# One hybrid SSD and differential-attention block with a top-4 mixture-of-experts layer

A Trainium2 kernel in Tile, and a series of changes to it. Each change is traced through the code, then its result is given.

The trunk projects the normalised input with split float32r matmuls, runs the SSD and attention branches, gates and mixes them, and leaves the residual rows in SBUF. A router picks four of 32 experts per token and ranks the tokens of each expert in `posm`. The expert loop handles 32 experts in groups of four: `gather_group` collects tokens into `w1` through the one-hot `oh`, `ups` and `downs` run 32-token parts into `yrow`, and `combine` adds them into four PSUM accumulators through `pgb`. Expert weights stream through a ring of 19 SBUF pages of 8 KiB, 12 pages per expert, refilled by `follow` from the SP queue. Tracked reads and writes, tag slots and `tc.manual_schedule` order the engines, and `tc.If` on the token counts chooses how many parts run.

## The inputs

The reference program's inputs, by name, type and shape:

~~~text
x: float32 [1, 256, 1024]
meta_tokens: float32 [16, 1024]
ln_in_g: float32 [1024]
ln_in_b: float32 [1024]
w_in: float32 [1, 1024, 8208]
b_gate: float32 [1, 2048]
conv_w: float32 [1, 4, 2048]
conv_b: float32 [1, 2048]
dt_bias: float32 [1, 16]
a_log: float32 [1, 16]
d_skip: float32 [1, 16]
ssd_norm_w: float32 [1, 1024]
w_ssd_out: float32 [1, 1024, 1024]
lam_q1: float32 [1, 64]
lam_k1: float32 [1, 64]
lam_q2: float32 [1, 64]
lam_k2: float32 [1, 64]
subln_w: float32 [1, 128]
w_da_out: float32 [1, 1024, 1024]
w_out: float32 [1, 1024, 1024]
ln1_g: float32 [1, 1024]
ln1_b: float32 [1, 1024]
w_router: float32 [1, 1024, 32]
b_router: float32 [1, 32]
w_gate_up: float32 [1, 32, 1024, 2048]
b_gate_up: float32 [1, 32, 2048]
w_down: float32 [1, 32, 1024, 1024]
b_down: float32 [1, 32, 1024]
ln2_g: float32 [1, 1024]
ln2_b: float32 [1, 1024]
~~~

## The kernel

This version passes the check below. Parts that the changes do not touch are left out, as marked.

~~~python
import math
from contextlib import ExitStack
import concourse.bass as bass
import concourse.tile as tile
from concourse import mybir
from concourse.masks import make_identity
from concourse._compat import with_exitstack
F32 = mybir.dt.float32
F32R = mybir.dt.float32r
BF = mybir.dt.bfloat16
I32 = mybir.dt.int32
U32 = mybir.dt.uint32
AF = mybir.ActivationFunctionType
ALU = mybir.AluOpType
AX = mybir.AxisListType
ET = mybir.EngineType
PSUM = bass.MemoryType.PSUM
D = 1024
KD = D // 128
NM = 16
NB = 2
S = 256
T = NM + S
HS = 16
PH = 64
GR = 4
NH = 8
NE = 32
TOPK = 4
LN_EPS = 1e-5
RMS_EPS = 1e-6
ALPHA = 2.0 ** 0.25
LAM0 = 0.8 - 0.6 * math.exp(-0.0)
O_Z = 0
O_X = 1024
O_DT = 3072
O_Q = 3088
O_K = O_Q + 1024
O_V = O_K + 1024
O_G = O_V + 1024
# ... lines 41 to 48 left out
):
    nc = tc.nc
    V, A, G, TE = nc.vector, nc.scalar, nc.gpsimd, nc.tensor
    cp = ctx.enter_context(tc.tile_pool(name="cp", bufs=1))
    pg = ctx.enter_context(tc.tile_pool(name="pg", bufs=1))
    wk = ctx.enter_context(tc.tile_pool(name="wk", bufs=2))
    ps = ctx.enter_context(tc.tile_pool(name="ps", bufs=1, space=PSUM))
    def page(i, shape, dt, name):
        return pg.tile([128] + list(shape), dt, tag=i if isinstance(i, str) else f"pg{i}", name=name)
    def pj(shape, name):
        return ps.tile(shape, F32, tag="pj", name=name, bufs=4)
    def ax(shape, name):
        axn[0] += 1
        return ps.tile(shape, F32, tag=("ax", "pd")[axn[0] % 2 if front[0] else 0], name=name, bufs=2)
    axn, front = [0], [True]
    def row_bc(ap, n):
        return ap.to_broadcast([128, n])
# ... lines 66 to 68 left out
    def small(shape):
        n = math.prod(shape[1:])
        t = fc[0:shape[0], fcn[0]:fcn[0] + n]
        fcn[0] += n
        assert fcn[0] <= 2 * D
        if len(shape) == 3:
            t = t.rearrange("p (a b) -> p a b", a=shape[1])
        return t
    def scratch(*slots):
        w2n[0] += 1
        return w2[:, slots[w2n[0] % len(slots)], :]
    ident = cp.tile([128, 128], F32, name="ident")
# ... lines 81 to 89 left out
    m1r = cp.tile([128, 128], F32R, name="m1r", tag="m1")
    A.copy(m1r, m1f)
    trib = cp.tile([128, 2, 128], BF, name="trib", tag="tri")
# ... lines 93 to 95 left out
    iota0 = cp.tile([128, NE], F32, name="iota0")
    G.iota(iota0, pattern=[[1, NE]], base=0, channel_multiplier=0, allow_small_or_imprecise_dtypes=True)
    eye4 = cp.tile([128, NE], F32, name="eye4")
# ... lines 99 to 101 left out
    grp4 = cp.tile([128, 4], F32, name="grp4")
# ... lines 103 to 105 left out
    iota = cp.tile([128, 128], F32, name="iota")
    G.iota(iota, pattern=[[1, 128]], base=1, channel_multiplier=0, allow_small_or_imprecise_dtypes=True)
    def rsqrt(v, n, rows=128, name="r"):
        t = wk.tile([128, 16], F32, tag="rs_t", name=name + "t")[:rows, :n]
        r = wk.tile([128, 16], F32, tag="rs_r", name=name + "r", bufs=3)[:rows, :n]
# ... lines 111 to 123 left out
    def rsqrt_act(v, n, name, between=None):
        t = wk.tile([128, 16], F32, tag="rs_t", name=name + "t")[:, :n]
        r = wk.tile([128, 16], F32, tag="rs_r", name=name + "r", bufs=3)[:, :n]
        A.activation(t, v, AF.Sqrt)
        if between:
            between()
        V.reciprocal(r, t)
        V.tensor_mul(t, r, r)
        V.tensor_mul(t, t, v)
        V.tensor_scalar(r, r, -0.5, None, ALU.mult)
        V.scalar_tensor_tensor(r, t, -3.0, r, ALU.add, ALU.mult)
        return r
    def mm3(p, wh, wl, xh, xl, k, first, last):
        TE.matmul(p, wh, xh, start=first, stop=False)
        TE.matmul(p, wh, xl, start=False, stop=False)
        TE.matmul(p, wl, xh, start=False, stop=last)
    state = {"raw": 0, "half": 0}
    def fetch(src, name, at=None):
        i = state["raw"]
        state["raw"] += 1
        raw = page((0, 1, 6)[i % 3] if at is None else at, [src.shape[1], src.shape[2]], F32, f"wr_{name}")
        nc.sync.dma_start(raw, src)
        return raw, name
    def split_part(raw, name, s, E):
        h = raw.shape[1] // 2
        i = state["half"]
        state["half"] += 1
        hl = page(3 + i % 3, [2, h, raw.shape[2]], F32R, f"wh_{name}_{s}")
        r = raw[:, s * h:(s + 1) * h, :]
        A.copy(hl[:, 0], r)
        E.tensor_sub(hl[:, 1], r, hl[:, 0].bitcast(F32))
        return hl
    def stage(src, name, pool=False, at=None, raw=None):
        raw = raw or fetch(src, name, at)
        return [split_part(*raw, s, G if pool and s else V) for s in range(2)]
    def row(hl, k, cs):
        n = hl[0].shape[2]
        return hl[k // n][:, 0, k % n, cs], hl[k // n][:, 1, k % n, cs]
    def w_cols(w, c0):
        return w[0, :, c0:c0 + 256].rearrange("(k p) c -> p k c", p=128)
    def proj_t(w, c0, xh, xl, lo_t, n, evac, name, pool=False, acc_ps=None, parts=None):
        hl = parts or stage(w_cols(w, c0), name, pool)
        p = [(acc_ps or pj)([128, n], f"{name}_{j}") for j in range(2)]
        for k in range(KD):
            for j in range(2):
                mm3(p[j], *row(hl, k, slice(j * 128, (j + 1) * 128)),
                    xh[:, k, lo_t:lo_t + n], xl[:, k, lo_t:lo_t + n], k, k == 0, k == KD - 1)
        for j in range(2):
            evac(j, p[j])
    xt = page(7, [NB, D], F32, "xt")
    mt = page(15, [D], F32, "mt")[:NM]
    NV = 64 + 16 + 16 + 8 + 1
# ... lines 176 to 184 left out
    lamv = cp.tile([1, 4, 64], F32, name="lamv", tag="pb")
    gb = page(16, [2, D], F32, "gb0")
    hh = cp.tile([128, NB, D], F32, name="hh", tag="hh")
    hTh = pg.tile([128, KD, T], F32R, tag="d1", name="hTh")
    hTl = pg.tile([128, KD, T], F32R, tag="d2", name="hTl")
    hm = mt
    def rows(v):
        return v.rearrange("(t p) -> t p", p=128)
    early = {}
    with tc.manual_schedule(engines={ET.SP, ET.PE, ET.DVE, ET.Activation, ET.Pool}):
# ... lines 195 to 217 left out
        mv3 = wk.tile([128, 3, 2], F32, tag="mv3", name="mv3", bufs=1)
        V.memset(mv3[:, 2, :], 1.0)
        ve3 = wk.tile([128, 3], F32, tag="ve3", name="ve3", bufs=1)
        for b in (0, 2, 1):
            src, nr = (xt[:, b, :], 128) if b < 2 else (mt, NM)
            sb_ = wk.tile([128, 2, 6], F32, tag="bst", name=f"bst{b}", bufs=3)[:nr]
# ... lines 224 to 239 left out
        p4 = [ps.tile([128, T], F32, tag="pd", name=f"xbc4_{j}", bufs=2) for j in range(2)]
        def turn_in(k):
            p = hp[k] = pj([128, T], f"hT{k}")
            TE.transpose(p[:, 0:NM], hm[:, k * 128:(k + 1) * 128], ident[:NM, :NM])
            for b in range(NB):
                TE.transpose(p[:, NM + b * 128:NM + (b + 1) * 128], hh[:, b, k * 128:(k + 1) * 128], ident)
        def scale_in(k):
            f, p = w2[:, k % 4, 0:T], hp[k]
            if k % 2:
                A.activation(f, p, AF.Identity, bias=vT3[:, 8 + k:9 + k], scale=vT3[:, k:k + 1])
            else:
                V.tensor_scalar(f, p, vT3[:, k:k + 1], vT3[:, 8 + k:9 + k], ALU.mult, ALU.add)
        def split_in(k):
            f = w2[:, k % 4, 0:T]
            A.copy(hTh[:, k, :], f)
            V.tensor_sub(hTl[:, k, :], f, hTh[:, k, :].bitcast(F32))
        def front4(k):
            for j in range(2):
                mm3(p4[j], *row(hl4, k, slice(j * 128, (j + 1) * 128)), hTh[:, k, :], hTl[:, k, :],
                    k, k == 0, k == KD - 1)
        LAG = 3
# ... lines 261 to 286 left out
        vT2 = cp.tile([128, 16], F32, name="vT2")
# ... lines 288 to 306 left out
    bct = pg.tile([128, 8, T], F32, tag="d4", name="bct")
    xst = pg.tile([128, 8, T], F32, tag="d5", name="xst")
    def xbc_chunk(cc):
        dst = (xst, 2 * cc) if cc < 4 else (bct, 2 * cc - 8)
        d = dst[0][:, dst[1]:dst[1] + 2, :]
        def evac(j, p):
            t = 2 * cc + j
            o = d[:, j, :]
            A.activation(o, p, AF.Identity, bias=vT[:, 64 + t:65 + t], scale=vT[:, 48 + t:49 + t])
            for s in range(1, 4):
                wc = vT[:, (3 - s) * 16 + t:(3 - s) * 16 + t + 1]
                V.scalar_tensor_tensor(o[:, s:], p[:, :T - s], wc, o[:, s:], ALU.mult, ALU.add)
# ... lines 319 to 324 left out
        e = wk.tile([128, 2, T], F32, tag="sil", name=f"sil{cc}")
# ... lines 326 to 328 left out
    def z_chunk(cc):
        hl = stage(w_cols(w_in, O_Z + cc * 256), f"z{cc}")
        ps_ = [pj([128, 256], f"z{cc}_{b}") for b in range(NB)]
        for k in range(KD):
            for b in range(NB):
                sl = slice(NM + b * 128, NM + (b + 1) * 128)
                mm3(ps_[b], hTh[:, k, sl], hTl[:, k, sl], *row(hl, k, slice(0, 256)), k, k == 0, k == KD - 1)
        for b in range(NB):
            p = ps_[b]
            o = sz[:, b, cc * 256:(cc + 1) * 256]
            A.activation(o, p, AF.Tanh, scale=0.5)
            V.scalar_tensor_tensor(o, o, 1.0, p, ALU.add, ALU.mult)
    SS = {}
    def ssd_am(c):
        for nm, a in (("h", avh), ("l", avl)):
            t = page({"h": 7, "l": 8}[nm], [16, 128], F32R, f"am{nm}{c}")
            SS["am" + nm, c] = t
            G.tensor_tensor(t, triu[:, None, :].to_broadcast([128, 16, 128]),
                            a.bitcast(F32)[:, 1 + c, :, None].to_broadcast([128, 16, 128]), ALU.mult)
# ... lines 348 to 360 left out
    def ssd_cb(c):
        p = ax([128, GR, 128], f"cb_ps{c}")
        sl = slice(NM + c * 128, NM + (c + 1) * 128)
        for g in range(GR):
            TE.matmul(p[:, g, :], bct[:, g, sl], bct[:, 4 + g, sl], start=True, stop=True)
        t = scratch(c).rearrange("p (g s) -> p g s", g=GR)
        V.tensor_tensor(t, p, triu[:, None, :].to_broadcast([128, GR, 128]), ALU.mult)
        SS["cb", c] = t
# ... lines 369 to 439 left out
    def ssd_norm(c):
        y = SS["y"][:, c, :]
        G.tensor_mul(y, y, sz[:, c, :])
        sq = sqt
        st = wk.tile([128, 4], F32, tag="sst", name=f"sst{c}")
        for g in range(GR):
            A.activation(sq, y[:, g * 256:(g + 1) * 256], AF.Square, accum_out=st[:, g:g + 1])
        V.tensor_scalar(st, st, 1.0 / 256.0, 4.0 * RMS_EPS, ALU.mult, ALU.add)
        r = rsqrt(st, 4, name=f"sn{c}")
        y4 = y.rearrange("p (g e) -> p g e", e=256)
        V.tensor_tensor(y4, y4, r[:, :, None].to_broadcast([128, 4, 256]), ALU.mult)
    def ssd_yT():
        yh = page(11, [KD, S], F32R, "yTh")
        yl = page(10, [KD, S], F32R, "yTl")
        for k in range(KD):
            p = ax([128, S], f"yT{k}")
            for c in range(NB):
                TE.transpose(p[:, c * 128:(c + 1) * 128], SS["y"][:, c, k * 128:(k + 1) * 128], ident)
            nw = vT[:, 96 + k:97 + k]
            A.activation(yh[:, k, :], p, AF.Identity, scale=nw)
            V.scalar_tensor_tensor(yl[:, k, :], p, nw, yh[:, k, :].bitcast(F32), ALU.mult, ALU.subtract)
        SS["yT"] = (yh, yl)
    AT = {}
    def k_chunk(cc):
        if cc == 0:
            AT["k"] = pg.tile([128, NH, T], F32, tag="d5", name="kT")
        def evac(j, p):
            A.copy(AT["k"][:, 2 * cc + j, :], p)
        proj_t(w_in, O_K + cc * 256, hTh, hTl, 0, T, evac, f"k{cc}")
# ... lines 469 to 475 left out
        def evac(j, p):
            hd = (2 * cc + j) % 4
            A.copy(t[0:64, hd, :, 0:64], p[0:64].rearrange("p (c q) -> p c q", q=64))
            A.copy(t[64:128, hd, :, 64:128], p[64:128].rearrange("p (c q) -> p c q", q=64))
        proj_t(w_in, O_Q + cc * 256, hTh, hTl, NM, S, evac, f"q{cc}")
    def v_chunk(cc):
# ... lines 482 to 486 left out
        vt = wk.tile([128, 2, T], F32, tag="sil", name=f"vT{cc}")
        def evac(j, p):
            A.copy(vt[:, j, :], p)
# ... lines 490 to 500 left out
    KE = [NM + 64, NM + 128, NM + 192, NM + 256]
    PO = [0, 128, 272, 528]
    PWID = 800
    def att_init():
        pt = page(12, [2, 1024], F32, "pbuf")
        AT["p"] = pt
        for i in range(2):
            G.memset(pt[:, i, KE[0]:128], 0.0)
            G.memset(pt[:, i, PO[2] + KE[2]:PO[2] + 256], 0.0)
        V.memset(AT["wx"][:, 0:2, :, 0:64], 0.0)
        AT["o"] = page(13, [NB, NH, 128], F32, "oda")
        AT["oss"] = small([128, NH, NB])
    def att_scores(h):
# ... lines 514 to 523 left out
        mx = wk.tile([128, 4], F32, tag="mx", name=f"mx{h}")
# ... lines 525 to 527 left out
        sm = wk.tile([128, 4], F32, tag="sm", name=f"sm{h}")
# ... lines 529 to 532 left out
    def att_out(h):
# ... lines 534 to 536 left out
        sd = wk.tile([128, 4, 64], F32, tag="sd", name=f"sd{h}")
        V.tensor_tensor(sd, eye2[:, None, :].to_broadcast([128, 4, 64]),
                        sm[:, :, None].to_broadcast([128, 4, 64]), ALU.mult)
        wp = ax([128, 512], f"wT_ps{h}")
        for c in range(4):
            TE.matmul(wp[:, c * 64:(c + 1) * 64], pt[:, PO[c]:PO[c] + 128], sd[:, c, :], start=True, stop=True)
        for c in (2, 3):
            TE.matmul(wp[:, 128 + c * 64:192 + c * 64], pt[:, PO[c] + 128:PO[c] + 256], sd[:, c, :],
                      start=True, stop=True)
        TE.matmul(wp[0:NM, 384:448], pt[:, PO[1] + 128:PO[1] + 144], sd[:, 1, :], start=True, stop=True)
        TE.matmul(wp[0:NM, 448:512], pt[:, PO[3] + 256:PO[3] + 272], sd[:, 3, :], start=True, stop=True)
        wt = scratch(0, 1, 2, 3)
        A.copy(wt[:, 0:384], wp[:, 0:384])
        wx = AT["wx"][:, h % 2]
        A.copy(wx[:, :, 64:128], wp[0:NM, 384:512].rearrange("p (a q) -> p a q", q=64))
        op = ax([128, 2, 128], f"o_ps{h}")
        v, v2 = AT["v"], AT["v2"]
        hs = slice(h * 128, (h + 1) * 128)
        TE.matmul(op[:, 0, :], wt[:, 0:128], v[:, 0, hs], start=True, stop=False)
        TE.matmul(op[:, 0, :], wx[:, 0, :], v[0:NM, 1, hs], start=False, stop=True)
# ... lines 557 to 561 left out
        for b in range(NB):
            A.activation(sq[:, 0:128], op[:, b, :], AF.Square, accum_out=AT["oss"][:, h, b:b + 1])
    def att_norm(hf):
        if hf == 0:
            AT["oh"] = page(10, [KD, S], F32R, "oTh")
            AT["ol"] = page(11, [KD, S], F32R, "oTl")
        hs = slice(hf * 4, (hf + 1) * 4)
        t = wk.tile([128, 4, NB], F32, tag="ont", name=f"ont{hf}")
        V.tensor_scalar(t, AT["oss"][:, hs, :], 1.0 / 128.0, RMS_EPS, ALU.mult, ALU.add)
# ... lines 571 to 574 left out
        for h in range(hf * 4, hf * 4 + 4):
            p = ax([128, S], f"oT{h}")
            for b in range(NB):
                TE.transpose(p[:, b * 128:(b + 1) * 128], AT["o"][:, b, h, :], ident)
            A.activation(AT["oh"][:, h, :], p, AF.Identity, scale=sub8)
            V.scalar_tensor_tensor(AT["ol"][:, h, :], p, sub8, AT["oh"][:, h, :].bitcast(F32),
                                   ALU.mult, ALU.subtract)
    GT = {}
    gd = page("acc", [KD, S], F32, "gd")
    def gate_chunk(cc):
        if cc == 0:
            GT["s"] = page(15, [KD, S], F32, "gs")
        def evac(j, p):
            t = 2 * cc + j
            o = GT["s"][:, t, :] if t < 8 else gd[:, t - 8, :]
            A.activation(o, p, AF.Tanh, bias=nbg[:, t:t + 1], scale=0.5)
        proj_t(w_in, O_G + cc * 256, hTh, hTl, NM, S, evac, f"g{cc}")
    def ssd_out(cc):
        def evac(j, p):
            o = GT["s"][:, 2 * cc + j, :]
            V.scalar_tensor_tensor(o, o, 1.0, p, ALU.add, ALU.mult)
        proj_t(w_ssd_out, cc * 256, *SS["yT"], 0, S, evac, f"so{cc}")
    MG = {}
    def da_out(cc):
# ... lines 599 to 601 left out
        def evac(j, p):
            t = 2 * cc + j
            o = gd[:, t, :]
            V.scalar_tensor_tensor(o, o, 1.0, p, ALU.add, ALU.mult)
            V.tensor_add(o, o, GT["s"][:, t, :])
            A.copy(MG["h"][:, t, :], o)
            V.tensor_sub(MG["l"][:, t, :], o, MG["h"][:, t, :].bitcast(F32))
        proj_t(w_da_out, cc * 256, AT["oh"], AT["ol"], 0, S, evac, f"do{cc}", acc_ps=ax)
    mix = []
    def mix_chunk(cc):
        if cc == 0:
            for b in range(NB):
                for n in range(2):
                    mix.append(pj([128, 512], f"mix{b}{n}"))
        hl = stage(w_out[0, cc * 256:(cc + 1) * 256, :].rearrange("(a p) c -> p a c", p=128), f"wo{cc}",
                       at=None)
# ... lines 618 to 620 left out
        for a, b, n in abn:
            k = 2 * cc + a
            sl = slice(b * 128, (b + 1) * 128)
            mm3(mix[2 * b + n], MG["h"][:, k, sl], MG["l"][:, k, sl], *row(hl, a, slice(n * 512, (n + 1) * 512)),
                k, k == 0, k == KD - 1)
    xbc_chunk(4)
# ... lines 627 to 658 left out
    avh = cp.tile([128, 3, 16], F32R, name="avh")
    avl = cp.tile([128, 3, 16], F32R, name="avl")
# ... lines 661 to 724 left out
    gb1 = pg.tile([128, 2, D], F32, tag="d2", name="gb1")
    nc.gpsimd.dma_start(gb1[:, 0, :], row_bc(ln1_g, D))
    nc.gpsimd.dma_start(gb1[:, 1, :], row_bc(ln1_b, D))
    wr = wk.tile([128, KD, NE], F32, tag="sd", name="wr")
    nc.gpsimd.dma_start(wr, w_router[0].rearrange("(k p) e -> p k e", p=128))
    br = cp.tile([128, NE], F32, name="br")
# ... lines 731 to 734 left out
    bgt = [wk.tile([96, D], BF, tag="sil", name=f"bgt{i}") for i in range(2)]
    for i in range(2):
        r_, o_ = bgr[:, i * D:(i + 1) * D], bgt[i]
        A.copy(o_, r_)
        V.tensor_sub(r_, r_, o_)
        for q in (1, 2):
            A.copy(o_[32 * q:32 * q + 32], r_[32 * q:32 * q + 32])
        V.tensor_sub(r_[64:96], r_[64:96], o_[64:96])
        A.copy(o_[64:96], r_[64:96])
    sel = cp.tile([96, NE], BF, name="sel")
    V.tensor_add(sel, ident[:96, 0:32], ident[:96, 32:64])
    V.tensor_add(sel, sel, ident[:96, 64:96])
    for cc in range(4):
        da_out(cc)
# ... lines 749 to 751 left out
    wrg = cp.tile([128, KD, NE], F32, tag="pb", name="wrg")
    V.tensor_tensor(wrg, wr, vT2[:, 0:8, None].to_broadcast([128, KD, NE]), ALU.mult)
    h1T = pg.tile([128, KD, S], F32, tag="d1", name="h1T")
# ... lines 755 to 757 left out
    mv1 = wk.tile([128, 3, 2], F32, tag="mv3", name="mv1", bufs=1)[:, 0:NB]
    ve1 = wk.tile([128, 3], F32, tag="ve3", name="ve1", bufs=1)[:, 0:NB]
    lg = cp.tile([128, NB, NE], F32, name="lg")
    gt = cp.tile([128, NB, NE], F32, name="gt")
    cgb = gt
    lsc = wk.tile([128, 2], F32, tag="lsc", name="lsc", bufs=1)
    t8 = cp.tile([128, NB, 8], F32, name="t8")
    i8 = cp.tile([128, NB, 8], U32, name="i8")
    lsb = wk.tile([128, S], F32, tag="sd", name="lsb")
    bs1 = [wk.tile([128, 2, 6], F32, tag="bst", name=f"l1st{b}", bufs=3) for b in range(NB)]
    def residual(b, n):
        o = hh[:, b, n * 512:(n + 1) * 512]
        V.scalar_tensor_tensor(o, o, 2.0 * ALPHA, mix[2 * b + n], ALU.mult, ALU.add)
        V.bn_stats(bs1[b][:, n, :], o)
    def turn_res(b, q):
        p = pj([128, 4, 128], f"h1T{b}{q}")
        for j in range(4):
            k = 4 * q + j
            TE.transpose(p[:, j, :], hh[:, b, k * 128:(k + 1) * 128], ident)
        A.copy(h1T[:, 4 * q:4 * q + 4, b * 128:(b + 1) * 128], p)
    def logits(b, q):
        bs_ = slice(b * 128, (b + 1) * 128)
        for j in range(4):
            TE.matmul(lps[32 * j:32 * j + 32, bs_], wrg[:, 4 * q + j, :], h1T[:, 4 * q + j, bs_],
                      start=q == 0, stop=q == 1)
    with tc.manual_schedule(engines={ET.PE, ET.DVE, ET.Activation}):
        mix_chunk(3)
        A.activation(ve1, ident[:, 0:NB], AF.Sqrt)
        residual(0, 0)
        residual(0, 1)
# ... lines 788 to 791 left out
        for i, y_ in enumerate((8, 0)):
            for k in range(KD):
                q = 32 * (k % 4)
                TE.matmul(lps[q:q + 32, S + i:S + i + 1], wr[:, k, :], vT2[:, y_ + k:y_ + k + 1],
                          start=k < 4, stop=k >= 4)
        A.copy(lsc[:, 0:1], lps[:, S:S + 1])
        A.activation(lsc[:, 1:2], lps[:, S + 1:S + 2], AF.Copy, scale=-1.0)
        turn_res(1, 0)
# ... lines 800 to 810 left out
        r1 = rsqrt_act(ve1, NB, "r1")
        A.copy(lsb[:, 0:128], lps[:, 0:128])
        logits(1, 1)
        A.copy(lsb[:, 128:256], lps[:, 128:256])
        for b in range(NB):
            TE.matmul(lgp[:, b, :], lsb[:, b * 128:(b + 1) * 128], eye4, start=True, stop=True)
        for b in range(NB):
            V.scalar_tensor_tensor(lg[:, b, :], cgb[:, 1, :], mv1[:, b, 0:1], lgp[:, b, :], ALU.mult, ALU.add)
        V.scalar_tensor_tensor(ve1, mv1[:, :, 0], -1.0, r1, ALU.mult, ALU.mult)
        for b in range(NB):
            V.scalar_tensor_tensor(lg[:, b, :], lg[:, b, :], r1[:, b:b + 1], cgb[:, 0, :], ALU.mult, ALU.add)
        for b in range(NB):
            A.activation(h1[:, b, :], h1[:, b, :], AF.Identity, bias=ve1[:, b:b + 1], scale=r1[:, b:b + 1])
        for b in range(NB):
            V.max(t8[:, b, :], lg[:, b, :])
        for b in range(NB):
            V.max_index(i8[:, b, :], t8[:, b, :], lg[:, b, :])
        eq = cp.tile([128, NB, TOPK, NE], F32, tag="pb", name="eq")
        for b in range(NB):
            V.tensor_tensor(eq[:, b], iota0[:, None, :].to_broadcast([128, TOPK, NE]),
                            i8[:, b, 0:TOPK, None].to_broadcast([128, TOPK, NE]), ALU.is_equal)
    maskb = cp.tile([128, NB, NE], BF, name="maskb")
    with nc.allow_low_precision(reason="sums of at most one 1"):
        V.tensor_reduce(maskb, eq.rearrange("p b j e -> p b e j"), AX.X, ALU.add)
    pos = ax([128, NB, NE], "pos")
    TE.matmul(pos[:, 0, :], strib, maskb[:, 0, :], start=True, stop=True)
    TE.matmul(pos[:, 1, :], onesb, maskb[:, 0, :], start=True, stop=False)
    TE.matmul(pos[:, 1, :], strib, maskb[:, 1, :], start=False, stop=True)
    cnp = ax([1, NE], "cnp")
    TE.matmul(cnp, onesb[:, 0:1], maskb[:, 0, :], start=True, stop=False)
    TE.matmul(cnp, onesb[:, 0:1], maskb[:, 1, :], start=False, stop=True)
    posm = cp.tile([128, NB, NE], F32, name="posm")
    V.scalar_tensor_tensor(posm, pos, 1.0, maskb, ALU.add, ALU.mult)
    cnt = cp.tile([1, NE], I32, name="cnt")
    V.tensor_copy(cnt, cnp)
    cmf = cp.tile([1, 1], F32, name="cmf")
    V.tensor_reduce(cmf, cnp, AX.X, ALU.max)
    cmx = cp.tile([1, 1], I32, name="cmx")
    V.tensor_copy(cmx, cmf)
    nm1 = cp.tile([128, NB, 1], F32, name="nm1")
    gsum = cp.tile([128, NB], F32, name="gsum")
    gth = cp.tile([128, NB, NE], F32, name="gth")
    def gates():
        V.tensor_scalar(nm1, t8[:, :, 0:1], -1.0, None, ALU.mult)
        for b in range(NB):
            A.activation(gt[:, b, :], lg[:, b, :], AF.Exp, bias=nm1[:, b, :])
            V.scalar_tensor_tensor(gt[:, b, :], gt[:, b, :], 1.0, maskb[:, b, :], ALU.mult, ALU.mult,
                                   accum_out=gsum[:, b:b + 1])
        V.reciprocal(gsum, gsum)
        for b in range(NB):
            V.tensor_scalar(gt[:, b, :], gt[:, b, :], gsum[:, b:b + 1], None, ALU.mult)
        V.tensor_scalar(gth, gt, 0.5, None, ALU.mult)
    PGS = [9, "d4", "d5", 8, 7, "w2", "fc", 14, 12, 15, 10, 11, "acc", 6, 0, 1, 3, 4, 5]
    NS = len(PGS)
    PE_ = KD + KD // 2
    ES = 32
    GE = 128 // ES
    slot = {}
    def load_page(i, s=None):
        e, k = divmod(i, PE_)
        if e >= NE:
            return
        s = i % NS if s is None else s
        if s not in slot:
            slot[s] = page(PGS[s], [2, D], F32, f"ring{s}")
        t = slot[s]
        if k < KD:
            nc.sync.dma_start(t.rearrange("p u c -> p (u c)"), w_gate_up[0, e, k * 128:(k + 1) * 128, :])
        else:
            r = (k - KD) * 256
            w = w_down[0, e, r:r + 256, :].rearrange("(p a) c -> p a c", a=2)
            if i == NE * PE_ - 1:
                for a in range(2):
                    nc.sync.dma_start(t[:, a], w[:, a])
            else:
                nc.sync.dma_start(t, w)
    def weights(e, k):
        return slot[(e * PE_ + k) % NS]
    def follow(e, k):
        load_page(e * PE_ + k + NS)
    yrow = page(13, [2, D], F32, "yrow")
    G.memset(yrow[:, 1, :], 0.0)
    ext = page(16, [2 * D], F32, "ext")
    xTx = ext[:, 0:512].rearrange("p (k s) -> p k s", k=KD)
    oh = ext[:, 512:1024].rearrange("p (b s) -> p b s", b=NB)
    bdn, yx = ext[0:NE, 1024:2048], ext[0:64, 1024:2048]
    nc.scalar.dma_start(bdn, b_down[0])
    w1 = pg.tile([128, KD * T], F32, tag="d1", name="w1")
    eo = w1[:, 2 * D:2 * D + 128].rearrange("p (b s) -> p b s", b=NB)
    w1 = w1[:, 0:2 * D].rearrange("p (i k s) -> p i k s", i=2, k=KD)
    pgb = [[cp.tile([128, 128], F32, name=f"pgb{i}{b}", tag=t) for b, t in enumerate(ts)]
           for i, ts in enumerate((("m1", "tri"), ("pgb10", "pgb11")))]
    pgx = cp.tile([128, NB, 128], F32, tag="pb", name="pgx")[0:64]
    pgx = [pgx[:, b] for b in range(NB)]
    ap = [[pj([128, 512], f"acc{b}{n}") for n in range(2)] for b in range(NB)]
    def pick_group(g):
        for i in range(2):
            for b in range(NB):
                V.tensor_tensor(oh[:, b, 128 * i:128 * i + 128].rearrange("p (a s) -> p a s", a=GE),
                                iota[:, None, ES * i:ES * i + ES].to_broadcast([128, GE, ES]),
                                posm[:, b, g * GE:(g + 1) * GE, None].to_broadcast([128, GE, ES]), ALU.is_equal)
    def pick(e, off):
        for b in range(NB):
            V.tensor_scalar(eo[:, b, :], iota[:, 0:64], float(off), posm[:, b, e:e + 1], ALU.add, ALU.is_equal)
    def gather_group(name, ks, raw=False):
        for k0 in ks:
            p = ax([128, 2, 256], f"xg{name}{k0}")
            for j in range(2):
                k = k0 + j
                for b in range(NB):
                    TE.matmul(p[:, j, :], h1[:, b, k * 128:(k + 1) * 128], oh[:, b, :], start=b == 0, stop=b == 1)
            if raw:
                for j in range(2):
                    k = k0 + j
                    A.activation(w1[:, :, k, :], p[:, j, :].rearrange("p (i s) -> p i s", i=2), AF.Identity,
                                 bias=vT2[:, 8 + k:9 + k], scale=vT2[:, k:k + 1])
            else:
                A.copy(w1[:, :, k0:k0 + 2, :].rearrange("p i k s -> p k i s"),
                       p.rearrange("p k (i s) -> p k i s", i=2))
    def gather(eo, name):
        p = ax([128, KD, 64], f"xg{name}")
        for k in range(KD):
            for b in range(NB):
                TE.matmul(p[:, k, :], h1[:, b, k * 128:(k + 1) * 128], eo[:, b, :], start=b == 0, stop=b == 1)
        A.copy(xTx, p)
    def slots(oh, es, dst, name):
        m, n = oh.shape[2], es.stop - es.start
        pt = ax([128, S + 8], f"pt{name}")[0:m]
        for b in range(NB):
            TE.transpose(pt[:, b * 128:(b + 1) * 128], oh[:, b], ident)
        for b in range(NB):
            TE.matmul(pt[:, S:S + n], oh[:, b], gth[:, b, es], start=b == 0, stop=b == 1)
        gsl = wk.tile([128, 1], F32, tag="gsl", name=f"gsl{name}")[0:m]
        if n > 1:
            gd4 = wk.tile([128, GE], F32, tag="gd4", name=f"gd4{name}")
            V.scalar_tensor_tensor(gd4, pt[:, S:S + n], 1.0, grp4, ALU.mult, ALU.mult, accum_out=gsl)
        else:
            V.tensor_copy(gsl, pt[:, S:S + 1])
        for b in range(NB):
            A.activation(dst[b], pt[:, b * 128:(b + 1) * 128], AF.Copy, scale=gsl)
    def up32(e, k, w, p, x):
        for j in range(4):
            o = p[32 * j:32 * j + 32]
            if k == 0:
                for u in range(2):
                    TE.matmul(o[:, u, :], sel[:, e:e + 1].to_broadcast([96, 32]),
                              bgt[u][:, 256 * j:256 * j + 256], start=u == 0, stop=False)
            TE.matmul(o, x[:, k, :], w[:, :, 256 * j:256 * j + 256], start=False, stop=k == KD - 1)
    def act(p, co, t=None):
        gg, uu = hd[:, co:co + 256], hd[:, co + 256:co + 512]
        V.tensor_scalar(gg, p[:, 0, :], 7.0, None, ALU.min)
        if t is not None:
            A.activation(t, gg, AF.Tanh, scale=0.851)
        V.tensor_scalar(uu, p[:, 1, :], -7.0, 7.0, ALU.max, ALU.min)
        V.scalar_tensor_tensor(uu, uu, 1.0, gg, ALU.add, ALU.mult)
        if t is None:
            t = gg
            A.activation(t, gg, AF.Tanh, scale=0.851)
        V.scalar_tensor_tensor(uu, t, 1.0, uu, ALU.add, ALU.mult)
    def turn(co, name):
        p = ax([128, 2, 128], f"at{name}")
        for t in range(2):
            TE.transpose(p[:, t, :], hd[:, co + 256 + t:co + 512:2], ident)
        A.copy(hd[:, co:co + 256].rearrange("p (t s) -> p t s", t=2), p)
    def wps(shape, name):
        return ps.tile(shape, F32, tag="pd", name=name, bufs=2)
    def wps(shape, name):
        return ps.tile(shape, F32, tag="pd", name=name, bufs=2)
    def down32(k, w, p, co):
        at = hd[:, co:co + 256].rearrange("p (t s) -> p t s", t=2)
        for t in range(2):
            for j in range(4):
                TE.matmul(p[j * 32:(j + 1) * 32, :], at[:, t, k * 32:(k + 1) * 32],
                          w[:, t, j * 256:(j + 1) * 256], start=k == 0 and t == 0, stop=k == 3 and t == 1)
    def place(p, dst, r0):
        for j in range(4):
            o = dst[r0:r0 + 32, j * 256:(j + 1) * 256]
            if j * 32 == r0:
                A.copy(o, p[r0:r0 + 32, :])
            else:
                V.tensor_copy(o, p[j * 32:j * 32 + 32, :])
    def ups(e, parts, last):
        p = [wps([128, 2, 256], f"p{pt[4]}") for pt in parts]
        for k in range(KD):
            for pt, q in zip(parts, p):
                up32(e, k, weights(e, k), q, pt[0])
            if last:
                follow(e, k)
        for pt, q in zip(parts, p):
            act(q, pt[1], wk.tile([128, 256], F32, tag="sd", name=f"th{pt[4]}"))
    def downs(e, parts, last):
        for pt in parts:
            turn(pt[1], pt[4])
        p = [wps([128, 256], f"d{pt[4]}") for pt in parts]
        for k in range(KD // 2):
            for pt, q in zip(parts, p):
                down32(k, weights(e, KD + k), q, pt[1])
            if last:
                follow(e, KD + k)
        for pt, q in zip(parts, p):
            place(q, pt[2], pt[3])
    def combine(w, y, stop=False):
        for b in range(NB):
            for n in range(2):
                TE.matmul(ap[b][n], w[b], y[:, n * 512:(n + 1) * 512], start=False, stop=stop)
    def start_acc():
        gtp = ax([NE, S], "gtp")
        for b in range(NB):
            TE.transpose(gtp[:, b * 128:(b + 1) * 128], gt[:, b, :], ident)
        gT = wk.tile([NE, S], F32, tag="sd", name="gT")
        V.tensor_copy(gT, gtp)
        for b in range(NB):
            for n in range(2):
                TE.matmul(ap[b][n], gT[:, b * 128:(b + 1) * 128], bdn[:, n * 512:(n + 1) * 512], start=True, stop=False)
    def counts(e):
        return nc.values_load(cnt[0:1, e:e + 1], engines=(ET.PE, ET.DVE, ET.Activation, ET.SP), min_val=0, max_val=S)
    def arms(e, n, fill, tell):
        r0 = ES * (e % GE)
        pa = (w1[:, 0, :, r0:r0 + ES], 0, yrow[:, 0], r0, f"A{e}")
        pb_ = (w1[:, 1, :, r0:r0 + ES], 512, yrow[:, 1], r0, f"B{e}")
        pc = (xTx[:, :, 0:32], 1024, yx, 0, f"C{e}")
        pd_ = (xTx[:, :, 32:64], 1536, yx, 32, f"D{e}")
        pick(e, 64)
        with tc.If(n <= 32, label=f"x{e}") as c1:
            tell()
            ups(e, [pa], True)
            fill()
            downs(e, [pa], True)
        with c1.Else():
            with tc.If(n <= 64) as c2:
                tell()
                ups(e, [pa, pb_], True)
                fill()
                downs(e, [pa, pb_], True)
            with c2.Else():
                gather(eo, f"x{e}")
                slots(eo, slice(e, e + 1), pgx, f"x{e}")
                ups(e, [pa, pb_], False)
                tell()
                with tc.If(n > 96) as c3:
                    ups(e, [pc, pd_], True)
                    fill()
                    downs(e, [pa, pb_], False)
                    downs(e, [pc, pd_], True)
                with c3.Else():
                    ups(e, [pc], True)
                    fill()
                    downs(e, [pa, pb_], False)
                    downs(e, [pc], True)
                combine(pgx, yx)
    front[0] = False
    for i in range(NS):
        load_page(i)
    cts = {}
    pick_group(0)
    with tc.manual_schedule(engines={ET.PE, ET.DVE, ET.Activation, ET.SP}):
        gather_group("0", range(0, 8, 2), raw=True)
        cts[0] = counts(0)
        gates()
        for E, b in ((V, 0), (G, 1)):
            E.tensor_mul(h1[:, b, :], h1[:, b, :], gb1[:, 0, :])
            E.tensor_add(h1[:, b, :], h1[:, b, :], gb1[:, 1, :])
        hd = page("d2", [2 * D], F32, "hd")
        for e in range(NE):
            g, el = divmod(e, GE)
            if e + 1 < NE:
                cts[e + 1] = counts(e + 1)
            n = cts.pop(e)
            m = cts.get(e + 1)
            if el == GE - 1 and e + 1 < NE:
                pick_group(g + 1)
            if e + 1 == NE:
                A.activation(gsum, ident[:, 0:NB], AF.Sqrt)
                gb2 = slot[NE * PE_ % NS]
                nc.gpsimd.dma_start(gb2[:, 0, :], row_bc(ln2_g, D))
                nc.gpsimd.dma_start(gb2[:, 1, :], row_bc(ln2_b, D))
            def fill(e=e, g=g, el=el):
                if e == 0:
                    start_acc()
                    V.memset(yx, 0.0)
                if el == 0:
                    for i in range(2):
                        if e:
                            combine(pgb[i], yrow[:, i])
                        slots(oh[:, :, 128 * i:128 * i + 128], slice(g * GE, (g + 1) * GE), pgb[i], f"{'AB'[i]}{g}")
                if el == GE - 1 and e + 1 < NE:
                    gather_group(f"{g + 1}", range(0, 8, 2))
            def tell(m=m, e=e):
                if m is not None:
                    tc.mark_branch_hint_location(f"x{e + 1}", hint=m <= 32, engines=[ET.PE])
            arms(e, n, fill, tell)
        combine(pgb[1], yrow[:, 1])
    def ln2(nm):
        st2 = wk.tile([128, 2, 6], F32, tag="bst", name=f"st2{nm}", bufs=3)
        mv2 = wk.tile([128, 3, 2], F32, tag="mv3", name=f"mv2{nm}", bufs=1)
        ve2 = wk.tile([128, 3], F32, tag="ve3", name=f"ve2{nm}", bufs=1)
        sm2 = wk.tile([128, 4], F32, tag="sm", name=f"sm2{nm}")
        nm2 = wk.tile([128, 4], F32, tag="mx", name=f"nm2{nm}")
        sq2 = wk.tile([128, 16], F32, tag="rs_t", name=f"sq2{nm}")
        q = [(b, n, h1[:, b, n * 512:(n + 1) * 512], slice(n * 512, (n + 1) * 512))
             for b in range(NB) for n in range(2)]
        def center(i):
            b, n, o, cs = q[i]
            A.activation(o, o, AF.Identity, bias=nm2[:, b:b + 1])
            G.tensor_mul(o, o, gb2[:, 0, cs])
        def last_mul():
            o, cs = q[3][2:]
            V.scalar_tensor_tensor(o, o, mv2[:, 1, 0:1], gb2[:, 0, cs], ALU.subtract, ALU.mult)
        for i in range(2):
            V.scalar_tensor_tensor(q[i][2], q[i][2], ALPHA, ap[0][i], ALU.mult, ALU.add, accum_out=sm2[:, i:i + 1])
        V.tensor_scalar(nm2[:, 0:1], sm2[:, 0:1], sm2[:, 1:2], -1.0 / D, ALU.add, ALU.mult)
        A.activation(w1[:, 0].rearrange("p k s -> p (k s)"), h1[:, 0, :], AF.Square, bias=nm2[:, 0:1],
                     accum_out=sq2[:, 0:1])
        for i in (2, 3):
            V.scalar_tensor_tensor(q[i][2], q[i][2], ALPHA, ap[1][i - 2], ALU.mult, ALU.add)
            V.bn_stats(st2[:, i - 2, :], q[i][2])
        center(0)
        center(1)
        V.bn_aggr(mv2[:, 1, :], st2)
        V.tensor_scalar(ve2[:, 0:1], sq2[:, 0:1], 1.0 / D, LN_EPS, ALU.mult, ALU.add)
        V.tensor_scalar(nm2[:, 1:2], mv2[:, 1, 0:1], -1.0, None, ALU.mult)
        V.tensor_scalar(ve2[:, 1:2], mv2[:, 1, 1:2], LN_EPS, None, ALU.add)
        r2 = rsqrt_act(ve2[:, 0:2], NB, f"r2{nm}", between=last_mul)
        center(2)
        for i in (0, 1, 3, 2):
            b, n, o, cs = q[i]
            V.scalar_tensor_tensor(o, o, r2[:, b:b + 1], gb2[:, 1, cs], ALU.mult, ALU.add)
            (nc.scalar if i % 2 else nc.sync).dma_start(out[0, b * 128:(b + 1) * 128, cs], o)
    engines = {ET.PE, ET.DVE, ET.Activation, ET.Pool, ET.SP}
    with tc.If(nc.values_load(cmx, min_val=0, max_val=S) <= 128) as c:
        with tc.manual_schedule(engines=engines):
            combine(pgb[0], yrow[:, 0], stop=True)
            ln2("a")
    with c.Else():
        combine(pgb[0], yrow[:, 0])
        for e in range(NE):
            with tc.If(nc.values_load(cnt[0:1, e:e + 1], min_val=0, max_val=S) > 128):
                for k in range(PE_):
                    load_page(e * PE_ + k, (NE * PE_ + 1 + k) % NS)
                for off in (128, 192):
                    nm = f"{e}o{off}"
                    pick(e, off)
                    gather(eo, f"x{nm}")
                    slots(eo, slice(e, e + 1), pgx, f"x{nm}")
                    p = [wps([128, 2, 256], f"p{nm}{i}") for i in range(2)]
                    for k in range(KD):
                        for i in range(2):
                            up32(e, k, slot[(NE * PE_ + 1 + k) % NS], p[i], xTx[:, :, 32 * i:32 * i + 32])
                    for i in range(2):
                        act(p[i], 512 * i)
                        turn(512 * i, f"{nm}{i}")
                    p = [wps([128, 256], f"d{nm}{i}") for i in range(2)]
                    for k in range(KD // 2):
                        for i in range(2):
                            down32(k, slot[(NE * PE_ + 1 + KD + k) % NS], p[i], 512 * i)
                    for i in range(2):
                        place(p[i], yx, 32 * i)
                    combine(pgx, yx)
        for t in pgx:
            V.memset(t, 0.0)
        combine(pgx, yx, stop=True)
        with tc.manual_schedule(engines=engines):
            ln2("b")
_INS = [
# ... lines 1175 to 1177 left out
    "w_da_out", "w_out", "ln1_g", "ln1_b", "w_router", "b_router",
    "w_gate_up", "b_gate_up", "w_down", "b_down", "ln2_g", "ln2_b",
]
_OUTS = [((1, 256, 1024), "float32")]
def kernel(**inputs):
    import numpy as _np
    import concourse.bacc as _bacc
    from concourse.bass_utils import run_bass_kernel_spmd as _run
    nc = _bacc.Bacc("TRN2", target_bir_lowering=False, num_devices=1)
    arrays, args = {}, []
    for name in _INS:
        a = _np.ascontiguousarray(inputs[name])
        arrays[f"in_{name}_dram"] = a
        args.append(nc.dram_tensor(f"in_{name}_dram", a.shape, mybir.dt.from_np(a.dtype), kind="ExternalInput").ap())
    for i, (shape, dtype) in enumerate(_OUTS):
        dt = mybir.dt.from_np(_np.dtype(dtype))
        args.append(nc.dram_tensor(f"out_{i}_dram", shape, dt, kind="ExternalOutput").ap())
    with tile.TileContext(nc, schedule_with_timeline_sim=True) as tc:
        hybrid_trunk_kernel(tc, *args)
    r = _run(nc, [arrays], core_ids=[0])
    return r.results[0]["out_0_dram"]
~~~

## The check

Each version is built for the chip and then run in the instruction-level simulator with its race detector on. The run must end, and the outputs must be finite and agree with the reference within bounds. A version can fail by a data race (a PSUM bank conflict among them), a semaphore race, a deadlock, NaN or inf, wrong values, a read of memory that it has not written, or a refusal by the build. The simulator fills memory that was never written with NaN and refuses most reads of bytes that still belong to an earlier tile. Tile gives a tile its slot at its first write; tiles of one tag take their slots in the order in which the code first writes them, while other ready work may be reordered; a deadlock over slots is found when the kernel is built.

## Change 1, to the kernel above

~~~diff
--- before.py
+++ after.py
@@ -895,9 +895,7 @@
     oh = ext[:, 512:1024].rearrange("p (b s) -> p b s", b=NB)
     bdn, yx = ext[0:NE, 1024:2048], ext[0:64, 1024:2048]
     nc.scalar.dma_start(bdn, b_down[0])
-    w1 = pg.tile([128, KD * T], F32, tag="d1", name="w1")
-    eo = w1[:, 2 * D:2 * D + 128].rearrange("p (b s) -> p b s", b=NB)
-    w1 = w1[:, 0:2 * D].rearrange("p (i k s) -> p i k s", i=2, k=KD)
+    w1 = pg.tile([128, 2, KD, 128], F32, tag="d1", name="w1")
     pgb = [[cp.tile([128, 128], F32, name=f"pgb{i}{b}", tag=t) for b, t in enumerate(ts)]
            for i, ts in enumerate((("m1", "tri"), ("pgb10", "pgb11")))]
     pgx = cp.tile([128, NB, 128], F32, tag="pb", name="pgx")[0:64]
@@ -909,9 +907,11 @@
                 V.tensor_tensor(oh[:, b, 128 * i:128 * i + 128].rearrange("p (a s) -> p a s", a=GE),
                                 iota[:, None, ES * i:ES * i + ES].to_broadcast([128, GE, ES]),
                                 posm[:, b, g * GE:(g + 1) * GE, None].to_broadcast([128, GE, ES]), ALU.is_equal)
-    def pick(e, off):
+    def pick(e, off, name):
+        eo = wk.tile([128, NB, 64], F32, tag="sd", name=f"eo{name}")
         for b in range(NB):
             V.tensor_scalar(eo[:, b, :], iota[:, 0:64], float(off), posm[:, b, e:e + 1], ALU.add, ALU.is_equal)
+        return eo
     def gather_group(name, ks, raw=False):
         for k0 in ks:
             p = ax([128, 2, 256], f"xg{name}{k0}")
@@ -1030,7 +1030,7 @@
         pb_ = (w1[:, 1, :, r0:r0 + ES], 512, yrow[:, 1], r0, f"B{e}")
         pc = (xTx[:, :, 0:32], 1024, yx, 0, f"C{e}")
         pd_ = (xTx[:, :, 32:64], 1536, yx, 32, f"D{e}")
-        pick(e, 64)
+        eo = pick(e, 64, f"{e}")
         with tc.If(n <= 32, label=f"x{e}") as c1:
             tell()
             ups(e, [pa], True)
@@ -1149,7 +1149,7 @@
                     load_page(e * PE_ + k, (NE * PE_ + 1 + k) % NS)
                 for off in (128, 192):
                     nm = f"{e}o{off}"
-                    pick(e, off)
+                    eo = pick(e, off, nm)
                     gather(eo, f"x{nm}")
                     slots(eo, slice(e, e + 1), pgx, f"x{nm}")
                     p = [wps([128, 2, 256], f"p{nm}{i}") for i in range(2)]
~~~

The one-hot `eo` leaves the `d1` page of `w1` and becomes a `wk` tile of tag `sd`, which `pick` allocates, fills and returns before the branches of `arms`. Two things are to be checked: whether `ups` and `start_acc` can get `sd` slots in each arm while `eo` awaits its reads under `c2.Else()`, and whether every `gather` and `slots` call reads the `eo` its own `pick` returned.

Pool `wk` has `bufs=2`, so tag `sd` has two slots. `eo = pick(e, 64, f"{e}")` is written before `with tc.If(n <= 32, label=f"x{e}") as c1`, so one slot is taken when the conditional begins. Its readers, `gather` and `slots`, stand under `c2.Else()`, inside that conditional. A conditional is scheduled as one unit and `eo` belongs to the code around it, so its slot comes back only after `c1` and its `Else` have ended.

Further down the same arm stands `with tc.If(n > 96) as c3`. At e = 0 its body writes `thC0` and `thD0` in `ups(e, [pc, pd_], True)` and `gT` in `start_acc`, which uses both `sd` slots, and a nested block starts only with those slots free. Two minus one leaves one. `c3` waits for the slot of `eo`, `eo` waits for the end of `c1`, and `c1` cannot end before `c3`.

At the second place, `arms` and the final loop over `off` each pass the tile that `pick` has just returned, so the pairing is right. The circle over slots stops the build.

Verdict: it deadlocks.

Result: the version deadlocked.

~~~text
DeadlockException: Deadlock detected!
Tile thC0_4578 (needed by I-4487, BassTileConditionalBlock from kernel.py::1050) is waiting for a slot of tag 'sd' of pool 'wk' (bufs=2); only 1 of that tag's slots is held (by eo0_4004), but this control-flow block can't start until as many are free as its body uses.
If the tiles on a line above must be live at the same time, raise bufs= for their tag or give some of them another tag.
  line 1195, in kernel: with tile.TileContext(nc, schedule_with_timeline_sim=True) as tc:
~~~

## Change 2, to the kernel above

~~~diff
--- before.py
+++ after.py
@@ -895,9 +895,7 @@
     oh = ext[:, 512:1024].rearrange("p (b s) -> p b s", b=NB)
     bdn, yx = ext[0:NE, 1024:2048], ext[0:64, 1024:2048]
     nc.scalar.dma_start(bdn, b_down[0])
-    w1 = pg.tile([128, KD * T], F32, tag="d1", name="w1")
-    eo = w1[:, 2 * D:2 * D + 128].rearrange("p (b s) -> p b s", b=NB)
-    w1 = w1[:, 0:2 * D].rearrange("p (i k s) -> p i k s", i=2, k=KD)
+    w1 = pg.tile([128, 2, KD, 128], F32, tag="d1", name="w1")
     pgb = [[cp.tile([128, 128], F32, name=f"pgb{i}{b}", tag=t) for b, t in enumerate(ts)]
            for i, ts in enumerate((("m1", "tri"), ("pgb10", "pgb11")))]
     pgx = cp.tile([128, NB, 128], F32, tag="pb", name="pgx")[0:64]
@@ -909,9 +907,11 @@
                 V.tensor_tensor(oh[:, b, 128 * i:128 * i + 128].rearrange("p (a s) -> p a s", a=GE),
                                 iota[:, None, ES * i:ES * i + ES].to_broadcast([128, GE, ES]),
                                 posm[:, b, g * GE:(g + 1) * GE, None].to_broadcast([128, GE, ES]), ALU.is_equal)
-    def pick(e, off):
+    def pick(e, off, name):
+        eo = wk.tile([128, NB, 64], F32, tag="sd", name=f"eo{name}")
         for b in range(NB):
             V.tensor_scalar(eo[:, b, :], iota[:, 0:64], float(off), posm[:, b, e:e + 1], ALU.add, ALU.is_equal)
+        return eo
     def gather_group(name, ks, raw=False):
         for k0 in ks:
             p = ax([128, 2, 256], f"xg{name}{k0}")
@@ -1024,40 +1024,40 @@
                 TE.matmul(ap[b][n], gT[:, b * 128:(b + 1) * 128], bdn[:, n * 512:(n + 1) * 512], start=True, stop=False)
     def counts(e):
         return nc.values_load(cnt[0:1, e:e + 1], engines=(ET.PE, ET.DVE, ET.Activation, ET.SP), min_val=0, max_val=S)
-    def arms(e, n, fill, tell):
+    def arms(e, n, mark, tell):
         r0 = ES * (e % GE)
         pa = (w1[:, 0, :, r0:r0 + ES], 0, yrow[:, 0], r0, f"A{e}")
         pb_ = (w1[:, 1, :, r0:r0 + ES], 512, yrow[:, 1], r0, f"B{e}")
         pc = (xTx[:, :, 0:32], 1024, yx, 0, f"C{e}")
         pd_ = (xTx[:, :, 32:64], 1536, yx, 32, f"D{e}")
-        pick(e, 64)
-        with tc.If(n <= 32, label=f"x{e}") as c1:
-            tell()
-            ups(e, [pa], True)
-            fill()
-            downs(e, [pa], True)
-        with c1.Else():
-            with tc.If(n <= 64) as c2:
-                tell()
-                ups(e, [pa, pb_], True)
-                fill()
-                downs(e, [pa, pb_], True)
-            with c2.Else():
+        with tc.If(n > 32, label=f"x{e}") as c1:
+            with tc.If(n > 64) as c2:
+                eo = pick(e, 64, f"{e}")
                 gather(eo, f"x{e}")
                 slots(eo, slice(e, e + 1), pgx, f"x{e}")
                 ups(e, [pa, pb_], False)
                 tell()
                 with tc.If(n > 96) as c3:
                     ups(e, [pc, pd_], True)
-                    fill()
+                    mark()
                     downs(e, [pa, pb_], False)
                     downs(e, [pc, pd_], True)
                 with c3.Else():
                     ups(e, [pc], True)
-                    fill()
+                    mark()
                     downs(e, [pa, pb_], False)
                     downs(e, [pc], True)
                 combine(pgx, yx)
+            with c2.Else():
+                tell()
+                ups(e, [pa, pb_], True)
+                mark()
+                downs(e, [pa, pb_], True)
+        with c1.Else():
+            tell()
+            ups(e, [pa], True)
+            mark()
+            downs(e, [pa], True)
     front[0] = False
     for i in range(NS):
         load_page(i)
@@ -1084,21 +1084,22 @@
                 gb2 = slot[NE * PE_ % NS]
                 nc.gpsimd.dma_start(gb2[:, 0, :], row_bc(ln2_g, D))
                 nc.gpsimd.dma_start(gb2[:, 1, :], row_bc(ln2_b, D))
-            def fill(e=e, g=g, el=el):
+            def mark(m=m, e=e):
                 if e == 0:
                     start_acc()
                     V.memset(yx, 0.0)
-                if el == 0:
-                    for i in range(2):
-                        if e:
-                            combine(pgb[i], yrow[:, i])
-                        slots(oh[:, :, 128 * i:128 * i + 128], slice(g * GE, (g + 1) * GE), pgb[i], f"{'AB'[i]}{g}")
-                if el == GE - 1 and e + 1 < NE:
-                    gather_group(f"{g + 1}", range(0, 8, 2))
             def tell(m=m, e=e):
                 if m is not None:
-                    tc.mark_branch_hint_location(f"x{e + 1}", hint=m <= 32, engines=[ET.PE])
-            arms(e, n, fill, tell)
+                    tc.mark_branch_hint_location(f"x{e + 1}", hint=m > 32, engines=[ET.PE])
+            arms(e, n, mark, tell)
+            if el == GE - 1 and e + 1 < NE:
+                gather_group(f"{g + 1}", range(0, 8, 2))
+            if el == GE - 1 and e + 1 < NE or e == 0:
+                for i in range(2):
+                    if e:
+                        combine(pgb[i], yrow[:, i])
+                    h = g + 1 if e else 0
+                    slots(oh[:, :, 128 * i:128 * i + 128], slice(h * GE, (h + 1) * GE), pgb[i], f"{'AB'[i]}{h}")
         combine(pgb[1], yrow[:, 1])
     def ln2(nm):
         st2 = wk.tile([128, 2, 6], F32, tag="bst", name=f"st2{nm}", bufs=3)
@@ -1149,7 +1150,7 @@
                     load_page(e * PE_ + k, (NE * PE_ + 1 + k) % NS)
                 for off in (128, 192):
                     nm = f"{e}o{off}"
-                    pick(e, off)
+                    eo = pick(e, off, nm)
                     gather(eo, f"x{nm}")
                     slots(eo, slice(e, e + 1), pgx, f"x{nm}")
                     p = [wps([128, 2, 256], f"p{nm}{i}") for i in range(2)]
~~~

`eo` becomes an `sd` tile picked only when `n > 64`, the branches of `arms` are inverted, and the group work of `fill` moves after `arms`. Two things are to be checked: whether each group's `pgb` and `yrow` are combined exactly once before `slots` overwrites `pgb`, and whether `gather_group` and `slots` find `oh` and `w1` in the state their group needs.

`slots` first fills `pgb` for group 0 after `arms(0)`, where `if e:` skips `combine`. The next times are e = 3, 7, 11, 15, 19, 23 and 27: `combine(pgb[i], yrow[:, i])` takes groups 0 to 6, and `slots` then writes group `g + 1`. At e = 31 the condition is false, and group 7 is taken by the two `combine` calls after the loop. That is eight combines per half for eight groups. Each of the four arms runs `downs` on `pa`, so all 128 rows of `yrow[:, 0]` are written by el = 3. `yrow[:, 1]` starts from a memset, and its rows for an expert with at most 32 tokens meet zero rows of `pgb[1]`. `start_acc` opens `ap` in the `mark()` of every arm at e = 0, before any `combine`.

`pick_group(g + 1)` overwrites `oh` before `arms(e)` at el = 3, long after `slots` read group 0 at e = 0. Inside `arms` the one-hot that is picked and read is `eo`, not `oh`; `eo` is allocated inside the `n > 64` body and its readers, `gather` and `slots`, stand before `c3`, so its `sd` slot can come back before `c3` needs both. `gather_group` then rewrites `w1` after the last `ups` of the group, and `slots` reads the same new `oh` with `h = g + 1`. Tracked reads and writes keep these orders.

Verdict: it passes the check.

Result: the version passed the check.

## Change 3, on top of change 2

~~~diff
--- before.py
+++ after.py
@@ -866,6 +866,20 @@
     ES = 32
     GE = 128 // ES
     slot = {}
+    erow = {}
+    ordr = []
+    rk = cp.tile([96, NE], F32, name="rk")
+    G.memset(rk, float(NE - 11))
+    imp = dict(channel_multiplier=0, allow_small_or_imprecise_dtypes=True)
+    G.iota(rk[:, 0:4], pattern=[[1, 4]], base=0, **imp)
+    G.iota(rk[:, 4:19:3], pattern=[[1, 5]], base=4, **imp)
+    G.iota(rk[:, 5:19:3], pattern=[[-2, 5]], base=31, **imp)
+    G.iota(rk[:, 6:19:3], pattern=[[-2, 5]], base=30, **imp)
+    G.iota(rk[:, 19:31:3], pattern=[[2, 4]], base=9, **imp)
+    G.iota(rk[:, 20:31:3], pattern=[[2, 4]], base=10, **imp)
+    G.iota(rk[:, 21:31:3], pattern=[[1, 4]], base=17, **imp)
+    def row(e):
+        return bass.ds(erow[e], 1) if e in erow else slice(e, e + 1)
     def load_page(i, s=None):
         e, k = divmod(i, PE_)
         if e >= NE:
@@ -875,10 +889,10 @@
             slot[s] = page(PGS[s], [2, D], F32, f"ring{s}")
         t = slot[s]
         if k < KD:
-            nc.sync.dma_start(t.rearrange("p u c -> p (u c)"), w_gate_up[0, e, k * 128:(k + 1) * 128, :])
+            nc.sync.dma_start(t.rearrange("p u c -> p (u c)"), w_gate_up[0, row(e), k * 128:(k + 1) * 128, :].rearrange("e p c -> (e p) c"))
         else:
             r = (k - KD) * 256
-            w = w_down[0, e, r:r + 256, :].rearrange("(p a) c -> p a c", a=2)
+            w = w_down[0, row(e), r:r + 256, :].rearrange("e (p a) c -> (e p) a c", a=2)
             if i == NE * PE_ - 1:
                 for a in range(2):
                     nc.sync.dma_start(t[:, a], w[:, a])
@@ -1022,6 +1036,49 @@
         for b in range(NB):
             for n in range(2):
                 TE.matmul(ap[b][n], gT[:, b * 128:(b + 1) * 128], bdn[:, n * 512:(n + 1) * 512], start=True, stop=False)
+    def reorder():
+        ordr.append(cp.tile([1, NE], I32, tag="lg", name="ordr"))
+        sc = ext[0:96, 256:512]
+        key, P, tmp = (sc[:, 32 * i:32 * i + 32] for i in range(3))
+        kc, rank, ec = (sc[:, 128 + i:129 + i] for i in range(3))
+        cc = sc[0:NE, 131:132]
+        pT, gT = ext[0:NE, 0:256], hd[0:NE, 1024:1280]
+        on = wk.tile([128, 96], BF, tag="sd", name="on")
+        V.memset(on, 1.0)
+        c = ax([96, 2, NE], "cnb")
+        p = ax([NE, 2, S], "posT")
+        for b in range(NB):
+            TE.matmul(c[:, 0, :], on, maskb[:, b, :], start=b == 0, stop=b == 1)
+        for b in range(NB):
+            TE.matmul(c[0:NE, 1, 0:1], maskb[:, b, :], on[:, 0:1], start=b == 0, stop=b == 1)
+        for b in range(NB):
+            TE.transpose(p[:, 0, b * 128:(b + 1) * 128], posm[:, b, :], ident)
+        for b in range(NB):
+            TE.transpose(p[:, 1, b * 128:(b + 1) * 128], gth[:, b, :], ident)
+        A.copy(pT, p[:, 0, :])
+        A.copy(gT, p[:, 1, :])
+        V.scalar_tensor_tensor(key, c[:, 0, :], float(NE), iota0[0:96], ALU.mult, ALU.subtract)
+        V.tensor_scalar(key[:, 0:4], iota0[0:96, 0:4], -1.0, 1e6, ALU.mult, ALU.add)
+        V.scalar_tensor_tensor(tmp, key, 1.0, sel, ALU.mult, ALU.mult, accum_out=kc)
+        V.scalar_tensor_tensor(tmp, iota0[0:96], 1.0, sel, ALU.mult, ALU.mult, accum_out=ec)
+        V.scalar_tensor_tensor(tmp, key, kc, on[0:96, 0:NE], ALU.is_gt, ALU.mult, accum_out=rank)
+        V.tensor_scalar(P, rk, rank, None, ALU.is_equal)
+        V.tensor_copy(cc, c[0:NE, 1, 0:1])
+        V.tensor_copy(sel, P)
+        r = ax([1, 2, NE], "ordp")
+        TE.matmul(r[:, 1, :], ec[0:NE], P[0:NE], start=True, stop=True)
+        TE.matmul(r[:, 0, :], cc, P[0:NE], start=True, stop=True)
+        q = ax([128, 2, NB, NE], "posp")
+        for b in range(NB):
+            TE.matmul(q[:, 0, b, :], pT[:, b * 128:(b + 1) * 128], P[0:NE], start=True, stop=True)
+        for b in range(NB):
+            TE.matmul(q[:, 1, b, :], gT[:, b * 128:(b + 1) * 128], P[0:NE], start=True, stop=True)
+        V.tensor_copy(ordr[0], r[:, 1, :])
+        V.tensor_copy(cnt, r[:, 0, :])
+        V.tensor_copy(posm, q[:, 0])
+        V.tensor_copy(gth, q[:, 1])
+    def place_row(e):
+        erow[e] = nc.values_load(ordr[0][0:1, e:e + 1], engines=(ET.SP,), min_val=0, max_val=NE - 1)
     def counts(e):
         return nc.values_load(cnt[0:1, e:e + 1], engines=(ET.PE, ET.DVE, ET.Activation, ET.SP), min_val=0, max_val=S)
     def arms(e, n, mark, tell):
@@ -1075,6 +1132,8 @@
             g, el = divmod(e, GE)
             if e + 1 < NE:
                 cts[e + 1] = counts(e + 1)
+            if GE <= e + 2 < NE:
+                place_row(e + 2)
             n = cts.pop(e)
             m = cts.get(e + 1)
             if el == GE - 1 and e + 1 < NE:
@@ -1100,6 +1159,8 @@
                         combine(pgb[i], yrow[:, i])
                     h = g + 1 if e else 0
                     slots(oh[:, :, 128 * i:128 * i + 128], slice(h * GE, (h + 1) * GE), pgb[i], f"{'AB'[i]}{h}")
+            if e == 1:
+                reorder()
         combine(pgb[1], yrow[:, 1])
     def ln2(nm):
         st2 = wk.tile([128, 2, 6], F32, tag="bst", name=f"st2{nm}", bufs=3)
@@ -1146,6 +1207,8 @@
         combine(pgb[0], yrow[:, 0])
         for e in range(NE):
             with tc.If(nc.values_load(cnt[0:1, e:e + 1], min_val=0, max_val=S) > 128):
+                if e >= GE:
+                    place_row(e)
                 for k in range(PE_):
                     load_page(e * PE_ + k, (NE * PE_ + 1 + k) % NS)
                 for off in (128, 192):
~~~

A `reorder` step after the second expert permutes `cnt`, `posm`, `gth` and `sel` from position four on, and weight loads index experts through registers read from `ordr`. Two things are to be checked: whether every page that `load_page` fetches belongs to the expert its position holds after `reorder`, and whether the scratch in `ext`, `hd` and tag `lg` overlaps no value still to be read.

`follow(e, k)` loads page 12e + k + 19: k = 0 to 4 belongs to position e + 1, k = 5 to 11 to e + 2. Positions 0 to 3 use the static slice. Their keys run from 1e6 to 1e6 − 3 against at most 256 × 32 = 8192 elsewhere, so they rank 0 to 3, and `rk[:, 0:4]` holds 0 to 3. `reorder` runs after e = 1, and from e = 2 `place_row(e + 2)` sets the register before `arms(e)` fetches that position's first page; the tail calls `place_row(e)` before its loads. Keys are distinct and `rk` holds each of 0 to 31 once, so `P` is a permutation. `ordr`, `cnt`, `posm`, `gth` and `sel` all go through that `P`, so pages and positions agree.

`pT` and `sc` take `ext` columns 0–255 and 256–511, which are `xTx`; `oh` begins at 512 and `yx` at 1024. `xTx` and `hd` columns 1024–1279 are written and consumed within one expert's arm, so both are dead between experts. `gates()` reads `lg` before the loop, and `ordr` takes that slot at its first write, in `reorder`. No live value is overwritten.

Verdict: it passes the check.

Result: the version passed the check.

## Change 4, on top of change 3

~~~diff
--- before.py
+++ after.py
@@ -889,10 +889,10 @@
             slot[s] = page(PGS[s], [2, D], F32, f"ring{s}")
         t = slot[s]
         if k < KD:
-            nc.sync.dma_start(t.rearrange("p u c -> p (u c)"), w_gate_up[0, row(e), k * 128:(k + 1) * 128, :].rearrange("e p c -> (e p) c"))
+            nc.sync.dma_start(t.rearrange("p u c -> p (u c)"), w_gate_up[0, e, k * 128:(k + 1) * 128, :])
         else:
             r = (k - KD) * 256
-            w = w_down[0, row(e), r:r + 256, :].rearrange("e (p a) c -> (e p) a c", a=2)
+            w = w_down[0, e, r:r + 256, :].rearrange("(p a) c -> p a c", a=2)
             if i == NE * PE_ - 1:
                 for a in range(2):
                     nc.sync.dma_start(t[:, a], w[:, a])
@@ -909,7 +909,9 @@
     oh = ext[:, 512:1024].rearrange("p (b s) -> p b s", b=NB)
     bdn, yx = ext[0:NE, 1024:2048], ext[0:64, 1024:2048]
     nc.scalar.dma_start(bdn, b_down[0])
-    w1 = pg.tile([128, 2, KD, 128], F32, tag="d1", name="w1")
+    w1 = pg.tile([128, KD * T], F32, tag="d1", name="w1")
+    eo = w1[:, 2 * D:2 * D + 128].rearrange("p (b s) -> p b s", b=NB)
+    w1 = w1[:, 0:2 * D].rearrange("p (i k s) -> p i k s", i=2, k=KD)
     pgb = [[cp.tile([128, 128], F32, name=f"pgb{i}{b}", tag=t) for b, t in enumerate(ts)]
            for i, ts in enumerate((("m1", "tri"), ("pgb10", "pgb11")))]
     pgx = cp.tile([128, NB, 128], F32, tag="pb", name="pgx")[0:64]
~~~

`load_page` indexes `w_gate_up` and `w_down` by the static `e` again, and `w1` returns to a larger `d1` tile with an `eo` view, while `reorder`, `place_row` and the allocating `pick` stay. Two things are to be checked: whether the weights loaded for each position match the expert that `reorder` puts in `cnt`, `posm`, `gth` and `sel`, and whether `gather` and `slots` receive the `eo` that `pick` returns.

`reorder` still runs after e = 1 and sends `cnt`, `posm`, `gth` and `sel` through `P`. Position 4 takes the expert of rank 4, position 5 that of rank 31, position 6 that of rank 30. `place_row(e + 2)` still fills `erow`, but the two lines that used `row(e)` now read `w_gate_up[0, e, ...]` and `w_down[0, e, ...]`, where `e` is the position. At position 5 `gather_group` collects the tokens of expert `ordr[5]`, `sel[:, e:e + 1]` picks that expert's bias and `slots` its gates, while `up32` and `down32` multiply by the weights of expert 5. Positions 0 to 3 agree by construction. Even with equal counts on the other 28 experts, position 5 would hold expert 31.

Inside `pick`, `eo` is a local `sd` tile, and both `arms` and the final loop pass the returned tile to `gather` and `slots`. The new view of `w1` at columns 2048 to 2175 is not what they receive, and `w1` keeps its [2, 8, 128] layout in columns 0 to 2047. That place holds. Everything read is written and finite, so the mismatch appears as tokens sent through other experts' weights, and the output disagrees with the reference.

Verdict: it gives wrong values.

Result: the version gave wrong values.

~~~text
output 0 (1, 256, 1024): relative error 3.124e-01 (under 2e-2 is asked for); farthest at (0, 241, 892): -1.705336093902588 for 3.0000247955322266
~~~
